# A change to a kernel

A Trainium2 kernel in raw Bass for eight cores. Each change is traced through the code before it is run; then its result is given, and at the end why.

## The inputs

From the reference program:

~~~python
D_MODEL = 1024
BATCH = 2
SEQ = 16384
DEPTH = 2
DEC_BATCH = 8
DEC_SEQ = 16
PAST_LEN = 1024
CHUNK = 64
WINDOW = 128
N_WIN_CHUNKS = WINDOW // CHUNK
HEAD_DIM = 64
N_Q_HEADS = 8
N_KV_HEADS = 2
GROUP = N_Q_HEADS // N_KV_HEADS
ATTN_WIDTH = N_Q_HEADS * HEAD_DIM
KV_WIDTH = N_KV_HEADS * HEAD_DIM
POOL_WINDOWS = (2, 4, 8, 16)
N_POOL_GROUPS = 4
POOL_WIDTH = 512
POOL_GROUP_DIM = POOL_WIDTH // N_POOL_GROUPS
POOL_MAXW = max(POOL_WINDOWS)
POOL_HIST = POOL_MAXW - 1
N_BRANCHES = 2
IN_WIDTH = ATTN_WIDTH + 2 * KV_WIDTH + POOL_WIDTH + N_BRANCHES * D_MODEL
D_FF = 2816
CONV_WIDTH = 3
CONV_HIST = CONV_WIDTH - 1
EPS = 1e-6
NEG_INF = -1e30
kernel_name = "hybrid_streaming_swa_pool_convffn_step"
def setup_inputs(seed: int = 0) -> dict:
    key = jax.random.key(seed)
    ks = jax.random.split(key, 24)
    def nrm(k, shape, scale):
        return jax.random.normal(k, shape, jnp.float32) * scale
    return {
        'x_prompt': nrm(ks[0], (BATCH, SEQ, D_MODEL), 1.0),
        'x_sample': nrm(ks[1], (DEC_BATCH, DEC_SEQ, D_MODEL), 1.0),
        'cache_k': nrm(ks[2], (DEPTH, DEC_BATCH, WINDOW, N_KV_HEADS, HEAD_DIM), 1.0),
        'cache_v': nrm(ks[3], (DEPTH, DEC_BATCH, WINDOW, N_KV_HEADS, HEAD_DIM), 1.0),
        'state_pool': nrm(ks[4], (DEPTH, DEC_BATCH, POOL_HIST, POOL_WIDTH), 1.0),
        'state_conv': nrm(ks[5], (DEPTH, DEC_BATCH, CONV_HIST, 2 * D_FF), 1.0),
        'norm_mix': 1.0 + nrm(ks[6], (DEPTH, D_MODEL), 0.05),
        'w_in': nrm(ks[7], (DEPTH, D_MODEL, IN_WIDTH), D_MODEL ** -0.5),
        'q_norm': 1.0 + nrm(ks[8], (DEPTH, HEAD_DIM), 0.05),
        'k_norm': 1.0 + nrm(ks[9], (DEPTH, HEAD_DIM), 0.05),
        'sinks': nrm(ks[10], (DEPTH, N_Q_HEADS), 1.0),
        'w_pool': nrm(ks[11], (DEPTH, N_POOL_GROUPS, POOL_GROUP_DIM, POOL_GROUP_DIM), POOL_GROUP_DIM ** -0.5),
        'pool_scale': 1.0 + nrm(ks[12], (DEPTH, POOL_WIDTH), 0.05),
        'w_br_attn': nrm(ks[13], (DEPTH, ATTN_WIDTH, D_MODEL), ATTN_WIDTH ** -0.5),
        'w_br_pool': nrm(ks[14], (DEPTH, POOL_WIDTH, D_MODEL), POOL_WIDTH ** -0.5),
        'gate_bias': nrm(ks[15], (DEPTH, N_BRANCHES, D_MODEL), 0.01),
        'w_out': nrm(ks[16], (DEPTH, D_MODEL, D_MODEL), D_MODEL ** -0.5),
        'norm_ffn': 1.0 + nrm(ks[17], (DEPTH, D_MODEL), 0.05),
        'w_up': nrm(ks[18], (DEPTH, D_MODEL, 2 * D_FF), D_MODEL ** -0.5),
        'conv_w': nrm(ks[19], (DEPTH, CONV_WIDTH, 2 * D_FF), CONV_WIDTH ** -0.5),
        'conv_b': nrm(ks[20], (DEPTH, 2 * D_FF), 0.01),
        'w_down': nrm(ks[21], (DEPTH, D_FF, D_MODEL), D_FF ** -0.5),
    }
~~~

## The kernel

This version passes the check below. Parts that the changes do not touch are left out, as marked.

~~~python
from contextlib import ExitStack
import numpy as np
import concourse.bass as bass
import concourse.mybir as mybir
from concourse.bass_utils import run_bass_kernel_spmd
F32 = mybir.dt.float32
BF16 = mybir.dt.bfloat16
ACTF = mybir.ActivationFunctionType
ALU = mybir.AluOpType
NCORES = 8
D = 1024
KT = 8
OWN = 4096
HALO = 384
TS = 16
TP = HALO + OWN
TT = TP + TS
# ... lines 18 to 22 left out
NXS = 4
# ... lines 24 to 26 left out
class _Op:
    __slots__ = ("eng", "fn", "reads", "writes", "kind", "stream", "is_output", "eidx", "sidx",
                 "waits", "signal", "sig", "K", "epoch", "gidx", "chain", "alias",
                 "preds", "after", "succ", "left", "cost", "table", "size", "shared", "start", "end")
class _Probe:
# ... lines 32 to 34 left out
        self.ins = ()
        self.kw = {}
    def _take(self, what, kw, *names):
        self.what, self.out, self.ins, self.kw = what, kw["out"], [kw[n] for n in names if n in kw], kw
# ... lines 39 to 54 left out
    def dma_start(self, **kw):
        self._take("dma", kw, "in_")
    def memset(self, out, value):
        self._take("memset", {"out": out})
def _free(ap):
# ... lines 60 to 66 stand in the diff
    n = _free(p.out)
    op.table, op.size, op.shared = None, 0, False
    psum = any(r[0:2] == "ps" and r[2:].isdigit() for r in op.reads)
    if op.kind == "dma":
        op.size = max(int(np.prod(x.shape)) * (4 if x.dtype == F32 else 2) for x in (p.out, p.ins[0]))
        return 600.0 if op.eng == "pool" else 50.0
    if op.eng == "pe":
        if p.what == "transpose":
            return 56.0
        n = _free(p.ins[1])
# ... lines 77 to 83 stand in the diff
    if op.eng == "dve":
        op.shared = len(p.ins) == 2 and not psum
        if p.what == "tensor_copy" and p.ins[0].dtype == BF16:
            return n * 0.5 + 160
        return n / 0.96 + 165
    op.shared = True
    return n * (2.2 if p.what == "tensor_tensor" else 1.0) + 100
class Sched:
    ENGS = ["pe", "act", "dve", "pool", "sp"]
    def __init__(self, nc, es, nsem=4):
# ... lines 94 to 105 left out
        self.over = {}
# ... lines 107 to 119 left out
        o.chain = None
        self.ops.append(o)
        return o
    def dma(self, eng, fn, reads=(), writes=(), stream=None, is_output=False, chain=None):
        o = self.op(eng, fn, reads, writes)
        o.chain = chain
        o.kind = "dma"
        o.stream = stream
        o.is_output = is_output
        if stream not in self.stream_sem:
            self.stream_sem[stream] = self.es.enter_context(self.nc.semaphore(f"dsem_{stream}"))
            self.stream_cnt[stream] = 0
        o.sidx = self.stream_cnt[stream]
        self.stream_cnt[stream] += 1
        if is_output:
            self.out_streams.add(stream)
        return o
    def _edges(self):
# ... lines 138 to 140 left out
        for op in self.ops:
# ... lines 142 to 157 left out
            if op.kind == "dma":
# ... lines 159 to 163 left out
                while c is not None:
                    deps.pop(c, None)
                    c = c.chain
# ... lines 167 to 172 left out
    def arrange(self):
        self._edges()
        since = {e: [] for e in self.ENGS}
        for op in self.ops:
            op.cost = _estimate(op)
            op.succ = []
            op.after = [] if op.chain is None else [op.chain]
# ... lines 180 to 182 left out
            else:
                since[op.eng].append(op)
        for op in self.ops:
            op.left = len(op.preds) + len(op.after)
            for p in op.preds + op.after:
# ... lines 188 to 194 stand in the diff
            for p in op.preds:
                if p.kind != "dma" and p.eng == "pe" and op.eng == "pe":
                    t = max(t, p.start + p.cost)
                else:
                    t = max(t, p.end + (TO_PE if op.eng == "pe" else TO_OTHER))
# ... lines 200 to 205 stand in the diff
        order = []
        while len(order) < len(self.ops):
            t, e = min((max(free[e], min(x[0] for x in pend[e])), i) for i, e in enumerate(self.ENGS) if pend[e])
            e = self.ENGS[e]
            pick = min((x for x in pend[e] if x[0] <= t), key=lambda x: x[1])
            pend[e].remove(pick)
            op = pick[2]
            if op.table is not None and op.table != table:
                t += TABLE
                table = op.table
            op.start = t
            if op.shared:
                t = max(t, lock["pool" if e == "dve" else "dve"])
                lock[e] = t + op.cost
# ... lines 220 to 227 stand in the diff
                if q.left == 0:
                    released(q)
        self.ops = sorted(order, key=lambda o: (o.start, o.gidx))
    def _analyze(self):
# ... lines 232 to 236 left out
        for op in self.ops:
            deps = {}
            for r in op.reads:
                w = last_writer.get(r)
                if w is not None:
                    deps[w] = "raw"
                if r.startswith("ps"):
                    for rd in readers.get(r, ()):
                        if rd.eng != op.eng and rd not in deps:
                            deps[rd] = "rar"
            for wr in op.writes:
                w = last_writer.get(wr)
                if w is not None and w not in deps:
                    deps[w] = "waw"
                for rd in readers.get(wr, ()):
# ... lines 252 to 278 left out
            for Dp, t in deps.items():
# ... lines 280 to 289 left out
                cur = need.get(key)
# ... lines 291 to 304 left out
        for e in self.ENGS:
            for op in eng_ops[e]:
                if op.kind == "dma":
                    op.sig = (self.stream_sem[op.stream], 16 * (op.sidx + 1), 16)
                elif op.signal:
                    sem = self.eng_sems[e][op.epoch % self.nsem]
                    c = cnt.get(id(sem), 0) + 1
# ... lines 312 to 314 left out
    def emit(self):
# ... lines 316 to 318 left out
        def run(eh, name):
            for op in eng_ops[name]:
                for Dp in op.waits:
                    eh.wait_ge(Dp.sig[0], Dp.sig[1])
                ins = op.fn(eh)
                if op.sig is not None:
                    ins.then_inc(op.sig[0], op.sig[2])
# ... lines 326 to 328 left out
        with nc.Block() as block:
            @block.tensor
            def _(e):
                run(e, "pe")
            @block.scalar
            def _(e):
                run(e, "act")
            @block.vector
            def _(e):
                run(e, "dve")
            @block.gpsimd
            def _(e):
                run(e, "pool")
            @block.sync
            def _(e):
                run(e, "sp")
class Banks:
# ... lines 346 to 349 left out
        self.busy = set()
    def get(self):
        free = [b for b in range(self.n) if b not in self.busy]
        b = min(free, key=lambda x: self.rel[x])
        self.busy.add(b)
        return b
# ... lines 356 to 362 left out
    def put(self, *bs):
        for b in bs:
            self.clock += 1
            self.busy.discard(b)
            self.rel[b] = self.clock
# ... lines 368 to 373 left out
def build_nc():
    nc = bass.Bass("TRN2", target_bir_lowering=False)
    def din(name, shape, dt=F32):
        return nc.dram_tensor(name, list(shape), dt, kind="ExternalInput").ap()
    def dout(name, shape, dt=F32):
        return nc.dram_tensor(name, list(shape), dt, kind="ExternalOutput").ap()
# ... lines 380 to 404 left out
    xm = [nc.dram_tensor(f"xm{l}", [KT, 128, TT], F32, kind="Internal").ap() for l in range(2)]
    x1 = nc.dram_tensor("x1", [KT, 128, TT], F32, kind="Internal").ap()
    wb = nc.dram_tensor("wb", [2 * NU, 128, 4096], BF16, kind="Internal").ap()
    es = ExitStack()
    with es:
        S = Sched(nc, es)
        PB = Banks()
# ... lines 412 to 414 left out
        def alloc(name, shape, dt, phase="c"):
            n = int(np.prod(shape[1:])) * (4 if dt == F32 else 2)
# ... lines 417 to 419 left out
            t = nc.alloc_sbuf_tensor_at(name, list(shape), dt, offset=off)
            return t, off
        def sb(name, shape, dt):
            return alloc(name, shape, dt)[0]
        pv = sb("pv", [128, 2 * PVL], F32)
        hgb = sb("hgb", [128, 32], F32)
        esink = sb("esink", [128, 16], F32)
        epst = sb("epst", [128, 1], F32)
        hvt = sb("hvt", [128, 1], F32)
        invc = sb("invc_s", [128, 4, 16], F32)
        bones = sb("bones_s", [128, 128], BF16)
        ones = sb("ones_s", [128, 128], BF16)
        ident = sb("ident_s", [128, 128], BF16)
# ... lines 433 to 438 stand in the diff
        place["f"] = U0
        offs = {}
        def su(phase, name, shape, dt, res=None):
            t, off = alloc(name, shape, dt, phase)
            offs[name] = (phase, off)
            if res is None:
                res = [(name, 0, int(np.prod(shape[1:])) * (4 if dt == F32 else 2))]
            for (r, lo, hi) in res:
                S.region(r, off + lo, off + hi, phase)
            return t
# ... lines 449 to 467 left out
        def rows(name, n, size):
            return [(f"{name}{j}", j * size, (j + 1) * size) for j in range(n)]
        def over(name, base, delta, shape, dt, phase, res):
            off = offs[base][1] + delta
            t = nc.alloc_sbuf_tensor_at(name, list(shape), dt, offset=off)
            for (r, lo, hi) in res:
                S.region(r, off + lo, off + hi, phase)
            return t
        xn1 = su("m", "xn1", [128, KT, 512], BF16, rows("xn1_", KT, 1024))
        xn = [xn0, xn1]
# ... lines 478 to 484 stand in the diff
        Vw = [su("m", f"Vw{i}", [128, 4, 2, 66], BF16, rows(f"Vw{i}_", 4, 264)) for i in range(2)]
        pinb = [su("m", f"pinb{i}", [128, 528], F32, [(f"pinb{i}h", 0, 64), (f"pinb{i}", 64, 2112)]) for i in range(3)]
        win = [su("m", f"win{i}", [128, 528], F32) for i in range(2)]
        atok = [su("m", f"atok{i}", [128, 512], BF16) for i in range(2)]
        atok32 = over("atok32", "atok0", 0, [128, 512], F32, "b", [("atok32", 0, 2048)])
# ... lines 490 to 492 left out
        srt = [over(f"srt{i}", f"tg0{i}", 0, [128, 512], F32, "b", [(f"srt{i}", 0, 2048)]) for i in range(2)]
        sq = [over(f"sq{i}", f"tg1{i}", 0, [128, 512], BF16, "b", [(f"sq{i}", 0, 1024)]) for i in range(2)]
# ... lines 495 to 499 left out
        kg0 = su("m", "kg0", [128, HALO + TS], BF16)
        Vg0 = su("m", "Vg0", [128, 3, 2, 66], BF16, rows("Vg0_", 3, 264))
        Vsam = su("m", "Vsam", [128, 2, 66], BF16)
        o32 = su("m", "o32", [128, 128], F32)
        kn32s = su("m", "kn32s", [128, TS], F32)
        pss = su("m", "pss", [128, 4, 16], F32)
        phist = su("m", "phist", [128, 4, 16], F32, rows("ph", 4, 64))
        kn32p = su("m", "kn32p", [128, 128], F32)
        xnS = su("m", "xnS", [128, KT, 18], BF16, rows("xnS_", KT, 36))
        qS = su("m", "qS", [128, 4, 18], BF16)
        aTS = su("m", "aTS", [128, 4, 18], BF16)
# ... lines 511 to 518 stand in the diff
        xE = over("xE", "mixT", 4096, [128, KT, NE], BF16, "e", rows("xE_", KT, 2 * NE))
        dE = over("dE", "kn32p", 0, [128, 4, NE], BF16, "e", rows("dE", 4, 2 * NE))
        pS0, wS00, wS01 = [over(n, "tg01", 512 * i, [128, 4, 32], F32, "s", [(n, 0, 512)]) for i, n in enumerate(("pS0", "wS00", "wS01"))]
        wS0 = [wS00, wS01]
        q1 = over("q1", "w_out1", 0, [128, 4, 512], BF16, "s", rows("q1_", 4, 1024))
        onesf = over("onesf", "tg00", 0, [128, 128], F32, "s", [("onesf", 0, 512)])
        XG = 272
        xg0 = over("xg0", "mixT", 8192 - KT * XG * 2, [128, KT, XG], BF16, "g", rows("xg0_", KT, XG * 2))
        assert place["f"] <= offs["mixT"][1] + 8192 - KT * XG * 2, place
        psb = es.enter_context(nc.psum_tensor("psb", [128, 8, 512], F32))
        def pr(*bs):
            return [f"ps{b}" for b in bs]
# ... lines 531 to 534 left out
        def mm(out, lhsT, rhs, start, stop, reads, writes):
            S.op("pe", lambda e: e.matmul(out=out, lhsT=lhsT, rhs=rhs, start=start, stop=stop), reads=reads, writes=writes)
        def act(out, in_, func, reads, writes, **kw):
            S.op("act", lambda e: e.activation(out=out, in_=in_, func=func, **kw), reads=reads, writes=writes)
        def tt(eng, out, a, b, op, reads, writes):
            S.op(eng, lambda e: e.tensor_tensor(out=out, in0=a, in1=b, op=op), reads=reads, writes=writes)
        def stt(out, a, s, b, op0, op1, reads, writes):
            S.op("dve", lambda e: e.scalar_tensor_tensor(out=out, in0=a, scalar=s, in1=b, op0=op0, op1=op1),
                 reads=reads, writes=writes)
        def copy(eng, out, in_, reads, writes):
            S.op(eng, lambda e: e.tensor_copy(out=out, in_=in_), reads=reads, writes=writes)
        def dma(out, in_, reads, writes, stream, is_output=False, eng="sp", chain=None):
            return S.dma(eng, lambda e: e.dma_start(out=out, in_=in_), reads=reads, writes=writes, stream=stream,
                         is_output=is_output, chain=chain)
# ... lines 549 to 551 left out
        def load_first(n, after=()):
            i = UIDX[n]
            sz = UNITS[i][1]
            st = f"wf{wseq['n'] % NWS}"
            wseq["n"] += 1
            h = sz // 2
            c = dma(wt[n][:, 0:h], wun[i, :, 0:h], list(after), wres(n), st, eng="pool")
            dma(wt[n][:, h:sz], wun[i, :, h:sz], [], wres(n), st, eng="pool", chain=c)
        def load_w(l, *ns):
            for n in ns:
                i = l * NU + UIDX[n]
                sz = UNITS[UIDX[n]][1]
                st = f"w{wseq['n'] % NWS}"
                wseq["n"] += 1
                dma(wt[n][:, 0:sz], wb[i, :, 0:sz], [f"wb{i}"], wres(n), st, eng="act")
# ... lines 567 to 573 left out
        xst = {"n": 0}
        def xload(src, src_res, pair, segs, zero=None):
# ... lines 576 to 578 left out
            for (a, b, t) in segs:
                c = dma(xs[i][:, :, a:b], src[2 * pair:2 * pair + 2, :, t:t + b - a].rearrange("k p t -> p k t"),
                        src_res(pair, t, b - a), [f"xs{i}"], f"xs{i}", chain=c)
            if zero is not None:
                S.op("pool", lambda e: e.memset(xs[i][:, :, zero[0]:zero[1]], 0.0), writes=[f"xs{i}"])
# ... lines 584 to 586 left out
        chunks = {"xm0": [], "xm1": [], "x1": []}
        def res_of(nm):
            def f(pair, t, n):
                out = []
                for (lo, hi, tag) in chunks[nm]:
                    if t < hi and lo < t + n:
                        out.append(f"{nm}_{tag}_{pair}")
                assert out
                return out
            return f
        class NormJob:
            def __init__(self, src, src_res, segs, dst, dres, l, ni, zero=None, lead0=0, keep=None):
                self.keep = keep
                self.src, self.src_res, self.segs, self.dst, self.dres = src, src_res, segs, dst, dres
                self.l, self.ni, self.zero, self.lead0 = l, ni, zero, lead0
# ... lines 602 to 608 stand in the diff
                    A, B = self.A, self.B
                    if packed is not None:
                        src = packed[p, :, :, A:B]
                    else:
                        (a, b, c), = self.segs
                        src = self.src[2 * p:2 * p + 2, :, c:c + b - a].rearrange("k p t -> p k t")
                    dma(t[:, 2 * p:2 * p + 2, A:B], src, list(after), [f"{nm}{p}"], f"{nm}{p}")
                    return
# ... lines 617 to 650 stand in the diff
                    bk = self.bk
                else:
                    bk = PB.get()
                    mm(psb[:, bk, A:B], ones[:, :], nhl[:, 0, A:B], True, False, ["nh", "ones"], pr(bk))
                    mm(psb[:, bk, A:B], ones[:, :], nhl[:, 1, A:B], False, True, ["nl", "ones"], pr(bk))
                self.bk = bk
                act(psb[:, bk, A:B], psb[:, bk, A:B], ACTF.Ln, pr(bk) + ["epst"], pr(bk), bias=epst[:, 0:1], scale=1.0)
                act(psb[:, bk, A:B], psb[:, bk, A:B], ACTF.Exp, pr(bk), pr(bk), scale=-0.5)
            def scale(self, p):
                A, B = self.A, self.B
                if self.keep is not None:
                    X, o, xr = self.keep[0], 2 * p, f"{self.keep[1]}{p}"
                else:
                    i = self.slot[p]
                    X, o, xr = xs[i], 0, f"xs{i}"
                if p == 0 and self.lead0:
                    S.op("dve", lambda e: e.memset(self.dst[:, :, 0:self.lead0], 0.0), writes=[f"{self.dres}_{k}" for k in range(KT)])
                for h in range(2):
                    k = 2 * p + h
                    stt(self.dst[:, k, A:B], X[:, o + h, A:B], pvc(self.l, OFF_G[self.ni] + k, 1), psb[:, self.bk, A:B], ALU.mult, ALU.mult,
                        [xr, "pv"] + pr(self.bk), [f"{self.dres}_{k}"])
                if p == 3:
                    PB.put(self.bk)
            def loads(self):
                for p in range(4):
                    self.load(p)
# ... lines 677 to 690 left out
        def mixer_groups(l):
            gs = []
# ... lines 693 to 767 left out
        def qk_job(l, G, w, wr, c, a, gain_off, dests):
            bk = PB.get()
            X, xr = G.X
# ... lines 771 to 781 left out
        def b_keys(l, G):
# ... lines 783 to 788 left out
            qk_job(l, G, wv("kv", 8), "w_kv", 0, 0, OFF_GK, kd)
        def b_values(l, G, lo=0, hi=9):
            X, xr = G.X
            vb, vr = G.kv[2:4]
            vt = [(c, 128, vb[:, t, :, 0:64], f"{vr}{t}", t) for t, c in enumerate(G.tiles)]
            if G.samp is not None:
                vt.append((G.samp, TS, Vsam[0:TS, :, 0:64], "Vsam", None))
            for (c, n, dst, rn, t) in vt[lo:hi]:
                v_tile(X, xr, c, n, dst, rn, vs_o[l, 128 - TS:128, :] if t is None else vo_o[l] if G.last and t == 3 else None)
        def b_pool(l, G, j):
            X, xr = G.X
            wp = wv("pin", 8)
            P0 = 0 if G.own else G.C0 - 16
            bk = PB.get()
            for k in range(KT):
                mm(psb[:, bk, P0:G.N], wp[:, k, j * 128:(j + 1) * 128], X[:, k, P0:G.N], k == 0, k == KT - 1, ["w_pin", f"{xr}_{k}"], pr(bk))
            r = pst["n"] % 3
            pst["n"] += 1
            pb, ph = f"pinb{r}", f"pinb{r}h"
            en = ast["eng"]
            if G.own:
                act(pinb[r][:, 16:528], psb[:, bk, 0:512], ACTF.Copy, pr(bk), [pb])
                copy(en, pinb[r][:, 0:16], phist[:, j, :], [f"ph{j}"], [ph])
                n = 512
# ... lines 813 to 823 stand in the diff
            for i in range(4):
                d, lo = 1 << i, (2 << i) - 1
                dst, dr = wS0[i % 2], f"wS0{i % 2}"
                tt("dve", dst[:, i:4, lo:32], cur[:, i:4, lo:32], cur[:, i:4, lo - d:32 - d], ALU.add, [cr], [dr])
                stt(G.eD[0][:, i, G.samp - G.off:G.samp - G.off + TS], dst[:, i, 16:32], 1.0 / (2 << i), pS0[:, i, 16:32], ALU.mult,
                    ALU.subtract, [dr, "pS0"], [G.eD[1][i]])
                cur, cr = dst, dr
        def b_query(l, G, j):
            qk_job(l, G, wv("q", 8), "w_q", j, G.C0, OFF_GQ, [(G.C0, G.N, G.q[0][:, j, G.C0:G.N], G.q[1][j])])
        def b_stores(l, G):
            if G.samp is not None:
# ... lines 835 to 839 left out
        def stage_B(l, G, fill=()):
            fill = list(fill)
            def filler():
                if fill:
                    for s in fill.pop(0):
# ... lines 845 to 868 left out
        def stage_B_small(l, G):
            X, xr = G.X
            wkv, wq, wp = wv("kv", 8), wv("q", 8), wv("pin", 8)
            C0, N, P0 = G.C0, G.N, G.C0 - 16
# ... lines 873 to 890 left out
            cur, cr = pS, pn
            for i in range(4):
                d, lo = 1 << i, (2 << i) - 1
                dst, dr = wS[i % 2], f"win{i % 2}"
                tt("pool", dst[:, i:4, lo:W], cur[:, i:4, lo:W], cur[:, i:4, lo - d:W - d], ALU.add, cr, [dr])
                cur, cr = dst, [dr]
# ... lines 897 to 908 left out
            act(sq[s][:, 0:4 * nq], psb[:, bk, 0:4 * nq], ACTF.Square, pr(bk), [f"sq{s}"])
# ... lines 910 to 912 left out
            for t, c in enumerate(G.tiles):
                v_tile(X, xr, c, 128, Vg0[:, t, :, 0:64], f"Vg0_{t}", None)
            v_tile(X, xr, G.samp, TS, Vsam[0:TS, :, 0:64], "Vsam", vs_o[l, 128 - TS:128, :])
            qk_flush()
            copy("dve", xnS[:, :, :], X[:, :, C0:N], [f"{xr}_{k}" for k in range(KT)], [f"xnS_{k}" for k in range(KT)])
        def window(G, j, r, n, col, bk, b0):
            w = 2 << j
            ds = [1 << s for s in range(j + 1)]
            cur, cr = pinb[r], f"pinb{r}"
            rd = [cr, cr + "h"]
            for i, d in enumerate(ds):
                lo = 16 - sum(ds[i + 1:])
                dst, dr = win[i % 2], f"win{i % 2}"
                tt(ast["eng"], dst[:, lo:16 + n], cur[:, lo:16 + n], cur[:, lo - d:16 + n - d], ALU.add, rd, [dr])
                cur, cr = dst, dr
                rd = [cr]
# ... lines 929 to 940 stand in the diff
            pi = ast["n"] % 2
            a["pi"] = pi
            a["ab"] = ast["n"] % 2
            ast["n"] += 1
            for X, ((kx, kr), nk) in enumerate(((a["kp"], 128), (a["kc"], a["nkc"]))):
                b = PB.pair()
                for g in range(2):
                    mm(psb[0:nk, b + g, 0:4 * n].rearrange("p (h q) -> p h q", h=4), kx[g * 64:(g + 1) * 64, 0:nk],
                       G.q[0][g * 64:(g + 1) * 64, 0:4, col - G.qo:col - G.qo + n], True, True, [kr] + G.q[1], pr(b + g))
                act(psb[0:nk, b:b + 2, 0:4 * n], psb[0:nk, b:b + 2, 0:4 * n], ACTF.Exp, pr(b, b + 1), pr(b, b + 1), scale=0.125)
                tt("dve", PT[pi][0:nk, X, 0:8 * n].rearrange("p (g h q) -> p g h q", g=2, h=4),
                   psb[0:nk, b:b + 2, 0:4 * n].rearrange("p g (h q) -> p g h q", h=4),
                   expAB[X][0:nk, :, q0:q0 + n].rearrange("p (g h) q -> p g h q", g=2), ALU.mult,
                   pr(b, b + 1) + [f"exp{X}"], [f"PT{pi}_{X}"])
                PB.put(b, b + 1)
        def att_PV(l, G, a):
# ... lines 957 to 960 left out
            b = PB.pair()
# ... lines 962 to 976 left out
        def att_T(l, G, a):
            n, col, ab = a["n"], a["col"], a["ab"]
# ... lines 979 to 985 left out
        def att_steps(l, *Gs):
            A = [(G, a) for G in Gs for a in G.att]
# ... lines 988 to 999 left out
        def stage_E(l, G, m):
            C0, N = G.C0, G.N
            X, xr = G.eX
# ... lines 1003 to 1011 left out
            for a in range(2):
                b = PB.get()
                bG.append(b)
                for k in range(KT):
                    mm(psb[:, b, C0:N], wg[:, k, a * 256 + mi * 128:a * 256 + (mi + 1) * 128], X[:, k, C0 - O:N - O], k == 0, k == KT - 1,
                       [wgr, f"{xr}_{k}"], pr(b))
            for a in (1, 0):
                b = PB.get()
                bY.insert(0, b)
                for k in range(4):
                    mm(psb[:, b, C0:N], wbr[a][:, k, m * 128:(m + 1) * 128], src[a][0][:, k, C0 - O:N - O], k == 0, k == 3,
                       src[a][1] + (["w_bra"] if a == 0 else [f"w_brp{k}"]), pr(b))
            for a in range(2):
                act(tg[a][r][:, C0:N], psb[:, bG[a], C0:N], ACTF.Tanh, pr(bG[a]) + ["hgb"], [f"tg{a}{r}"],
                    bias=hgb[:, l * 16 + a * 8 + m:l * 16 + a * 8 + m + 1], scale=0.5)
            stt(psb[:, bY[1], C0:N], tg[1][r][:, C0:N], 1.0, psb[:, bY[1], C0:N], ALU.add, ALU.mult, pr(bY[1]) + [f"tg1{r}"], pr(bY[1]))
            stt(tg[0][r][:, C0:N], tg[0][r][:, C0:N], 1.0, psb[:, bY[0], C0:N], ALU.add, ALU.mult, pr(bY[0]) + [f"tg0{r}"], [f"tg0{r}"])
            tt("dve", G.eM[0][:, m, C0 - O:N - O], tg[0][r][:, C0:N], psb[:, bY[1], C0:N], ALU.add, [f"tg0{r}"] + pr(bY[1]), [f"{G.eM[1]}{m}"])
            PB.put(*bG, *bY)
        def out_mm(w, wr, c, src, sres, ks, K, bk, C0, N, O=0):
            for k in ks:
                mm(psb[:, bk, C0:N], w(k)[:, c * 128:(c + 1) * 128], src[:, k, C0 - O:N - O], k == 0, k == K - 1, [wr(k), f"{sres}{k}"], pr(bk))
        def stage_F(l, G):
# ... lines 1035 to 1043 stand in the diff
                parts = (range(0, 7), range(7, 8)) if h == 0 else (range(0, 8),)
                for ks in parts:
                    for c in range(4):
# ... lines 1047 to 1052 stand in the diff
                    PB.put(bks[c])
                    if hh == 1:
                        d = None
                        for (a, b, t) in G.rsegs:
                            d = dma(xm[l][2 * p:2 * p + 2, :, t:t + b - a].rearrange("k p t -> p k t"), xs[i][:, :, a:b],
                                [f"xs{i}"], [f"xm{l}_{G.i}_{p}"], f"xs{i}", True, chain=d)
            for (a, b, t) in G.rsegs:
                chunks[f"xm{l}"].append((t, t + b - a, f"{G.i}"))
        def ffn_groups(l):
            first = 192 if l == 0 else HALO
            total = TP - first + TS + 2
            n = -(-total // NFG)
            n += n % 2
            gs = []
            t = first
            for i in range(NFG):
# ... lines 1069 to 1071 left out
                g.samp = i == 0
                g.last = i == NFG - 1
                g.n = min(n - (TS + 2 if g.samp else 0), TP - t)
                g.NN = g.n + (TS + 2 if g.samp else 0)
# ... lines 1076 to 1134 left out
        def ffn_down(l, g, before_batch, extra=None):
# ... lines 1136 to 1138 left out
            def rload(p):
                slots[p] = xload(xm[l], res_of(f"xm{l}"), p, g.osegs)
            w = lambda k: wt[f"dn{k // 4}"][:, (k % 4) * 1024:(k % 4 + 1) * 1024]
            wr = lambda k: f"w_dn{k // 4}"
            for h in range(2):
                bks = [PB.get() for _ in range(4)]
# ... lines 1145 to 1166 left out
                for c in range(4):
                    p, hh = h * 2 + c // 2, c % 2
                    i = slots[p]
                    cuts = []
                    if l == 0 and g.t0 < HALO:
                        nh = min(HALO - g.t0, g.n)
# ... lines 1173 to 1199 left out
        def mix_norm(l, G, keep=None):
            src, sr = (xT, res_none) if l == 0 else (x1, res_of("x1"))
            return NormJob(src, sr, G.nsegs, G.X[0], G.X[1], l, 0, lead0=G.lead0, keep=keep)
        def fold_pool(l, g):
            br = wv("brp", 4)
            bks = [PB.get(), PB.get()]
# ... lines 1206 to 1215 left out
        nj1 = mix_norm(0, mg[0][1], keep=(xst1, "xst1_", None))
        wraw = [(atok32[:, :], "atok32"), (atok32[:, :], "atok32")]
        def tables(l, after=()):
# ... lines 1219 to 1231 left out
        def pool_map(l):
            for g in range(4):
                S.op("dve", lambda e, l=l, g=g: e.tensor_scalar(out=wpt[l][:, g * 128:(g + 1) * 128], in0=wraw[l][0][:, g * 128:(g + 1) * 128],
                                                                scalar1=pvc(l, OFF_PS + g, 1), scalar2=None, op0=ALU.mult),
                     reads=[wraw[l][1], "pv"], writes=[f"wpt{l}"])
        G0, G1, G2 = mg[0][0:3]
        nj2 = mix_norm(0, G2)
# ... lines 1239 to 1244 stand in the diff
        for (t, r, v) in ((onesf, "onesf", 1.0 / D), (epst, "epst", EPS), (ones, "ones", 1.0 / D), (bones, "bones", 0.0)):
# ... lines 1246 to 1256 stand in the diff
            load_first(n)
        for p in range(4):
            nj0.stat(p)
        nj0.root()
# ... lines 1261 to 1263 left out
        copy("dve", pS0[:, :, 0:16], sph[:, :, :], ["sph"], ["pS0"])
        for j in range(4):
            b_pool(0, G0, 3 - j)
        for p in range(4):
            nj1.stat(p)
        nj2.loads()
        copy("dve", xE[:, :, :], xn0[:, :, G0.C0:G0.N], [f"xn0_{k}" for k in range(KT)], [f"xE_{k}" for k in range(KT)])
        nj1.root()
        nj1.scales()
# ... lines 1273 to 1276 left out
        for l in range(2):
            act(esink[:, l * 8:(l + 1) * 8], pvc(l, OFF_SK, 8), ACTF.Exp, ["pv"], ["esink"])
            S.op("dve", lambda e, l=l: e.tensor_scalar(out=hgb[:, l * 16:(l + 1) * 16], in0=pvc(l, OFF_GB, 16), scalar1=0.5, scalar2=None,
                                                       op0=ALU.mult), reads=["pv"], writes=["hgb"])
# ... lines 1281 to 1284 left out
        for j in range(4):
            b_pool(0, G1, 3 - j)
            b_query(0, G1, j)
            nj2.stat(j)
            if j > 0:
# ... lines 1290 to 1296 stand in the diff
        for l in range(2):
            dma(vs_o[l, 0:128 - TS, :], cv_d[l, TS:128].rearrange("s g d -> s (g d)"), [], [], "misc_out", True)
            dma(kcp_o[l], cktm_d[l, TS:128, :], [], [], "misc_out", True)
        FFN_AFTER = {0: ["up2"], 1: ["up3"], 2: ["up4"], 3: ["up5"]}
        MIX_AFTER = {i: [n] for i, (n, _) in enumerate(MIX_UNITS)}
# ... lines 1302 to 1304 left out
        for l in range(2):
            S.epoch += 1
            gs, fs = mg[l], fg[l]
            if l == 0:
                nj2.root()
                nj2.scales()
                stage_B(0, G2, steps0[0:5])
                load_first("out1")
                for g in range(4):
                    fold_pool(0, g)
                for st in steps0[5]:
                    st()
                assert len(steps0) == 6
# ... lines 1318 to 1323 stand in the diff
                stage_B(1, gs[1], att_steps(1, gs[0]))
                stage_B(1, gs[2], merged(att_steps(1, gs[1]), folds))
                i0 = 1
            for i in range(i0, len(gs)):
                G = gs[i]
                S.epoch += 1
                Gs = [G] if not (l == 1 and i == 1) else [G, gs[0]]
                nxt = gs[i + 1] if i + 1 < len(gs) else None
                if l == 0 and i == 0:
                    job = None
                elif i + 2 < len(gs):
                    job = mix_norm(l, gs[i + 2])
                elif i + 1 == len(gs):
                    job = ffn_norm(l, fs[0])
                else:
                    job = None
                steps = att_steps(l, nxt) if nxt is not None and not (l == 0 and i == 0) else []
                if nxt is None:
                    load_w(l, "up0", "up1")
                if job is not None:
                    job.loads()
                for m in range(KT):
# ... lines 1346 to 1350 left out
                    if m in (1, 3, 5) and i > 0 and nxt is not None:
                        cast_next()
                    if job is not None:
                        if 1 <= m <= 4:
# ... lines 1355 to 1373 stand in the diff
            for i, g in enumerate(fs):
                S.epoch += 1
                end = g.last and l == 0
                first = None
                if i + 1 < NFG:
                    job = ffn_norm(l, fs[i + 1])
                elif l == 0:
                    first, job = mix_norm(1, mg[1][0]), mix_norm(1, mg[1][1])
# ... lines 1382 to 1389 stand in the diff
                        if j == 0:
                            first.loads()
                        if 1 <= j <= 4:
# ... lines 1393 to 1399 stand in the diff
                    if job is not None:
                        if j == 9:
                            job.loads()
                        if j in (11, 13, 15, 17):
                            job.stat((j - 11) // 2)
                        if j == 18:
                            job.stat_end()
# ... lines 1407 to 1414 stand in the diff
                        job.scales()
                ffn_down(l, g, before, mix_norm(1, mg[1][2]) if end else None)
        assert not castq
        S.emit()
    return nc
def _fm(a, k):
    C = a.shape[1]
    return np.ascontiguousarray(a.reshape(k, 128, C).transpose(1, 0, 2)).reshape(128, k * C)
def _pack_units(w_in, w_br_attn, w_br_pool, w_out, w_up, w_down):
    out = np.zeros((2 * NU, 128, 4096), np.float32)
    def put(l, n, a):
        out[l * NU + UIDX[n], :, 0:a.shape[1]] = a
    for l in range(2):
        wi = w_in[l]
        put(l, "kv", _fm(wi[:, 512:768], 8))
        q = wi[:, 0:512].reshape(1024, 2, 4, 64).transpose(0, 2, 1, 3).reshape(1024, 512)
        put(l, "q", _fm(q, 8))
        put(l, "pin", _fm(wi[:, 768:1280], 8))
        for mp in range(4):
            g0 = wi[:, 1280 + mp * 256: 1280 + (mp + 1) * 256]
            g1 = wi[:, 2304 + mp * 256: 2304 + (mp + 1) * 256]
            put(l, f"eg{mp}", _fm(np.concatenate([g0, g1], axis=1), 8))
        put(l, "bra", _fm(w_br_attn[l], 4))
# ... lines 1438 to 1444 left out
        for i in range(6):
            rows = w_down[l][i * 512:(i + 1) * 512]
# ... lines 1447 to 1482 left out
def kernel(x_prompt, x_sample, cache_k, cache_v, state_pool, state_conv,
# ... lines 1484 to 1491 left out
    B = x_prompt.shape[0]
# ... lines 1493 to 1544 left out
~~~

## The check

Each version is built for the chip and then run in the instruction-level simulator with its race detector on. The run must end, and the outputs must be finite and agree with the reference within bounds. A version can fail by a data race, a semaphore race, a deadlock, NaN or inf, wrong values, a read of memory that it has not written, or a refusal by the build. The simulator fills memory that was never written with NaN and refuses most reads of bytes that still belong to an earlier tile.

## Change 1, to the kernel above

~~~diff
--- before.py
+++ after.py
@@ -60,7 +60,7 @@
     return int(np.prod(ap.shape[1:]))
 TABLE_OF = {ACTF.Gelu: "gelu", ACTF.Tanh: "tanh", ACTF.Ln: "log", ACTF.Exp: "log"}
 TO_PE, TO_OTHER, DRAIN, TABLE = 144, 100, 160, 1280
-DMA_START, DMA_END, DMA_RATE = 1400, 600, 300.0
+DMA_START, DMA_END, DMA_RATE = 1400, 600, 280.0
 def _estimate(op):
     p = _Probe()
     op.fn(p)
@@ -77,7 +77,7 @@
         if p.ins[1].dtype == F32:
             return n * 4 / 2.4
         c = max(n / 2.4 + 2.5, 25.0)
-        return c / 2 if p.ins[0].shape[0] == 64 and n >= 256 else c
+        return c * 0.76 if p.ins[0].shape[0] == 64 and n >= 256 else c
     if op.eng == "act":
         op.table = TABLE_OF.get(p.kw["func"])
         return n * 0.835 + (260 if psum and "bias" in p.kw else 165)
@@ -188,7 +188,7 @@
                 p.succ.append(op)
         free = {e: 0.0 for e in self.ENGS}
         pend = {e: [] for e in self.ENGS}
-        table, served = None, 0.0
+        table, busy = None, {}
         lock = {"dve": 0.0, "pool": 0.0}
         def released(op):
             t = 0.0
@@ -200,6 +200,15 @@
             for p in op.after:
                 t = max(t, p.start + p.cost)
             pend[op.eng].append((t, op.gidx, op))
+        def serve(queue, t, size):
+            t = max(t + DMA_START, busy.get(queue, 0.0))
+            ends = sorted(u for q, u in busy.items() if q != queue and u > t)
+            left = float(size)
+            while ends and t + left * (1 + len(ends)) / DMA_RATE > ends[0]:
+                left -= (ends[0] - t) * DMA_RATE / (1 + len(ends))
+                t = ends.pop(0)
+            busy[queue] = t + left * (1 + len(ends)) / DMA_RATE
+            return busy[queue] + DMA_END
         for op in self.ops:
             if op.left == 0:
                 released(op)
@@ -220,8 +229,7 @@
             free[e] = t + op.cost
             op.end = t + op.cost + (DRAIN if e == "pe" else 0)
             if op.kind == "dma":
-                served = max(free[e] + DMA_START, served) + op.size / DMA_RATE
-                op.end = served + DMA_END
+                op.end = serve(e, free[e], op.size)
             order.append(op)
             for q in op.succ:
                 q.left -= 1
@@ -433,6 +441,7 @@
         hists = [sb(f"hists{l}", [128, NCH, 2], F32) for l in range(2)]
         xs = [sb(f"xsl{i}", [128, 2, 512], F32) for i in range(NXS)]
         nhl = sb("nhl", [128, 2, 512], BF16)
+        sqx = [sb(f"sqx{i}", [128, 512], F32) for i in range(3)]
         xn0 = sb("xn0", [128, KT, 512], BF16)
         U0 = place["c"]
         place["m"] = U0
@@ -478,7 +487,6 @@
         qT = su("m", "qT", [128, 4, 512], BF16, rows("qT", 4, 1024))
         dT1 = su("m", "dT1", [128, 4, 512], BF16, rows("dT1_", 4, 1024))
         aT = [su("m", f"aT{i}", [128, 4, 512], BF16) for i in range(2)]
-        su("m", "spare", [128, 2048], F32)
         PT = [su("m", f"PT{i}", [128, 2, 1024], BF16, rows(f"PT{i}_", 2, 2048)) for i in range(2)]
         dT = [su("m", "dT0", [128, 4, 512], BF16, rows("dT0_", 4, 1024)), dT1]
         kT = [su("m", f"kT{i}", [128, 512], BF16) for i in range(2)]
@@ -511,8 +519,10 @@
         dTS = su("m", "dTS", [128, 4, 18], BF16, rows("dTS", 4, 36))
         mixS = su("m", "mixS", [128, KT, 18], BF16, rows("mixS", KT, 36))
         su("m", "padE", [128, 64], BF16)
+        resS = su("m", "resS", [128, KT, 18], F32, rows("resS", 4, 144))
+        su("m", "padF", [128, 1952], BF16)
         mixT = su("m", "mixT", [128, KT, 512], BF16, rows("mixT", KT, 1024))
-        xst0 = over("xst0", "spare", 0, [128, KT, HALO + TS], F32, "s", rows("xst0_", 4, 8 * (HALO + TS)))
+        xst0 = over("xst0", "aT0", 0, [128, KT, HALO + TS], F32, "s", rows("xst0_", 4, 8 * (HALO + TS)))
         xst1 = over("xst1", "qT", 0, [128, KT, 512], F32, "s", rows("xst1_", 4, 4096))
         NE = 194 + TS
         mixE = over("mixE", "mixT", 0, [128, KT, NE], BF16, "e", rows("mixE", KT, 2 * NE))
@@ -602,7 +612,6 @@
                 self.A = min(s[0] for s in segs)
                 self.B = max(s[1] for s in segs)
                 self.slot = {}
-                self.acc = None
             def load(self, p, after=()):
                 if self.keep is not None:
                     t, nm, packed = self.keep
@@ -617,34 +626,30 @@
                 self.slot[p] = xload(self.src, self.src_res, p, self.segs, self.zero)
             def stat(self, p):
                 A, B = self.A, self.B
-                if self.keep is not None:
-                    X, xr = self.keep[0], f"{self.keep[1]}{p}"
-                    i = xst["n"] % NXS
-                    xst["n"] += 1
-                    if self.keep[2] is None:
-                        act(xs[i][:, :, A:B], X[:, 2 * p:2 * p + 2, A:B], ACTF.Square, [xr], [f"xs{i}"])
+                for h in range(2):
+                    k = 2 * p + h
+                    if self.keep is not None:
+                        X, xr, b = self.keep[0][:, k, A:B], f"{self.keep[1]}{p}", k % 3
                     else:
-                        act(xs[i][:, 0, A:B], X[:, 2 * p, A:B], ACTF.Square, [xr], [f"xs{i}"])
-                        tt("dve", xs[i][:, 1, A:B], X[:, 2 * p + 1, A:B], X[:, 2 * p + 1, A:B], ALU.mult, [xr, f"xs{i}"], [f"xs{i}"])
-                    if p == 0:
+                        i = self.slot[p]
+                        X, xr, b = xs[i][:, h, A:B], f"xs{i}", 0 if k == 0 else 1 + k % 2
+                    if self.keep is not None and self.keep[2] is not None and h == 1:
+                        tt("dve", sqx[b][:, A:B], X, X, ALU.mult, [xr], [f"sqx{b}"])
+                    else:
+                        act(sqx[b][:, A:B], X, ACTF.Square, [xr], [f"sqx{b}"])
+                    if self.keep is None:
+                        if k > 0:
+                            tt("pool", sqx[0][:, A:B], sqx[0][:, A:B], sqx[b][:, A:B], ALU.add, ["sqx0", f"sqx{b}"], ["sqx0"])
+                        continue
+                    if k == 0:
                         self.bk = PB.get()
-                    for h in range(2):
-                        mm(psb[:, self.bk, A:B], onesf[:, :], xs[i][:, h, A:B], p == 0 and h == 0, p == 3 and h == 1,
-                           ["onesf", f"xs{i}"], pr(self.bk))
-                    return
-                i = self.slot[p]
-                act(xs[i][:, :, A:B], xs[i][:, :, A:B], ACTF.Square, [f"xs{i}"], [f"xs{i}"])
-                if p > 0:
-                    a = self.acc
-                    tt("pool", xs[i][:, :, A:B], xs[a][:, :, A:B], xs[i][:, :, A:B], ALU.add, [f"xs{a}", f"xs{i}"], [f"xs{i}"])
-                self.acc = i
+                    mm(psb[:, self.bk, A:B], onesf[:, :], sqx[b][:, A:B], k == 0, k == KT - 1, ["onesf", f"sqx{b}"], pr(self.bk))
             def stat_end(self):
                 if self.keep is not None:
                     return
-                A, B, a = self.A, self.B, self.acc
-                tt("pool", xs[a][:, 0, A:B], xs[a][:, 0, A:B], xs[a][:, 1, A:B], ALU.add, [f"xs{a}"], [f"xs{a}"])
-                copy("pool", nhl[:, 0, A:B], xs[a][:, 0, A:B], [f"xs{a}"], ["nh"])
-                tt("pool", nhl[:, 1, A:B], xs[a][:, 0, A:B], nhl[:, 0, A:B], ALU.subtract, [f"xs{a}", "nh"], ["nl"])
+                A, B = self.A, self.B
+                copy("pool", nhl[:, 0, A:B], sqx[0][:, A:B], ["sqx0"], ["nh"])
+                tt("pool", nhl[:, 1, A:B], sqx[0][:, A:B], nhl[:, 0, A:B], ALU.subtract, ["sqx0", "nh"], ["nl"])
             def root(self):
                 A, B = self.A, self.B
                 if self.keep is not None:
@@ -813,11 +818,14 @@
             else:
                 n = G.PE - G.C0
                 act(pinb[r][:, 0:16 + n], psb[:, bk, P0:G.PE], ACTF.Copy, pr(bk), [pb, ph])
+            if G.i < 3 and G.samp is None:
+                PB.put(bk)
             window(G, j, r, n, G.C0, bk, 0 if G.own else G.C0)
             copy(en, phist[:, j, :], pinb[r][:, n:n + 16], [pb, ph], [f"ph{j}"])
             if G.samp is not None:
                 act(pS0[:, j, 16:32], psb[:, bk, G.samp:G.samp + TS], ACTF.Copy, pr(bk), ["pS0"])
-            PB.put(bk)
+            if not (G.i < 3 and G.samp is None):
+                PB.put(bk)
         def b_pool_sample(G):
             copy("dve", pss[:, :, :], pS0[:, :, 16:32], ["pS0"], ["pss"])
             cur, cr = pS0, "pS0"
@@ -929,12 +937,13 @@
             dr = G.eD[1][j]
             col = col - G.off
             c0 = 0
+            flat = G.i < 3 and G.samp is None
             if G.own and G.i == 1:
                 tt("dve", cur[:, 16:32], cur[:, 16:32], invc[:, j, :], ALU.mult, [cr, "invc"], [cr])
-                tt("dve", G.eD[0][:, j, col:col + 16], cur[:, 16:32], psb[:, bk, b0:b0 + 16], ALU.subtract, [cr] + pr(bk), [dr])
+                tt("dve", G.eD[0][:, j, col:col + 16], cur[:, 16:32], pinb[r][:, 16:32], ALU.subtract, [cr, f"pinb{r}"], [dr])
                 c0 = 16
-            stt(G.eD[0][:, j, col + c0:col + n], cur[:, 16 + c0:16 + n], 1.0 / w, psb[:, bk, b0 + c0:b0 + n], ALU.mult, ALU.subtract,
-                [cr] + pr(bk), [dr])
+            stt(G.eD[0][:, j, col + c0:col + n], cur[:, 16 + c0:16 + n], 1.0 / w, pinb[r][:, 16 + c0:16 + n] if flat else psb[:, bk, b0 + c0:b0 + n], ALU.mult, ALU.subtract,
+                [cr] + ([f"pinb{r}"] if flat else pr(bk)), [dr])
         ast = {"n": 0, "eng": "pool"}
         def att_S(l, G, a):
             n, col, q0 = a["n"], a["col"], a["q0"]
@@ -1035,9 +1044,11 @@
             C0, N = G.C0, G.N
             src, sr = (xT, res_none) if l == 0 else (x1, res_of("x1"))
             slots = {}
+            own = l == 1 and not G.own
             def rload(p):
                 slots[p] = xload(src, sr, p, G.rsegs)
-            rload(0); rload(1); rload(2); rload(3)
+            if not own:
+                rload(0); rload(1); rload(2); rload(3)
             for h in range(2):
                 w = wv(f"out{h}", 8)
                 bks = [PB.get() for _ in range(4)]
@@ -1047,6 +1058,16 @@
                         out_mm(lambda k: w[:, k, :], lambda k: f"w_out{h}", c, G.eM[0], G.eM[1], ks, KT, bks[c], C0, N, G.off)
                 for c in range(4):
                     p, hh = h * 2 + c // 2, c % 2
+                    if own:
+                        stt(resS[:, 2 * p + hh, :], psb[:, bks[c], C0:N], 0.5, resS[:, 2 * p + hh, :], ALU.mult, ALU.add,
+                            pr(bks[c]) + [f"resS{p}"], [f"resS{p}"])
+                        PB.put(bks[c])
+                        if hh == 1:
+                            d = None
+                            for (a, b, t) in G.rsegs:
+                                d = dma(xm[l][2 * p:2 * p + 2, :, t:t + b - a].rearrange("k p t -> p k t"),
+                                        resS[:, 2 * p:2 * p + 2, a - C0:b - C0], [f"resS{p}"], [f"xm{l}_{G.i}_{p}"], f"resS{p}", True, chain=d)
+                        continue
                     i = slots[p]
                     stt(xs[i][:, hh, C0:N], psb[:, bks[c], C0:N], 0.5, xs[i][:, hh, C0:N], ALU.mult, ALU.add,
                         pr(bks[c]) + [f"xs{i}"], [f"xs{i}"])
@@ -1239,6 +1260,7 @@
         ast["eng"] = "dve"
         nj0.loads()
         dma(pv[:], pvec, [], ["pv"], "c0")
+        nj1.loads()
         dma(hvt[:], hv_d, [], ["hvt"], "c1")
         dma(invc[:], invc_d, [], ["invc"], "c4")
         dma(sph[:], sph_d[0], [], ["sph"], "c5")
@@ -1246,11 +1268,9 @@
             S.op("dve", lambda e, t=t, v=v: e.memset(t[:], v), writes=[r])
         for h in range(2):
             S.op("dve", lambda e, h=h: e.memset(bones[h * 64:(h + 1) * 64, h * 64:(h + 1) * 64], 1.0 / 64), writes=["bones"])
-        load_first("kv", ["xst0_1"])
+        load_first("kv")
         load_first("pin")
         load_first("q")
-        for p in range(4):
-            nj1.load(p, ["w_kv"])
         dma(ident[:], ident_d, [], ["ident"], "c_ident", eng="pool")
         tables(0, ["w_pin"])
         for n in ("brp", "bra", "eg0", "eg1", "eg2", "eg3", "out0"):
@@ -1290,7 +1310,6 @@
                 for st in steps0.pop(0):
                     st()
         nj2.stat_end()
-        nj2.loads()
         b_stores(0, G0)
         for l in range(2):
             dma(hists[l][:], scT_d[l], [], [f"hists{l}"], "c5")
@@ -1318,6 +1337,11 @@
                 i0 = 0
             else:
                 tables(1)
+                for p in range(4):
+                    d = None
+                    for (a, b, t) in gs[0].rsegs:
+                        d = dma(resS[:, 2 * p:2 * p + 2, a - gs[0].C0:b - gs[0].C0], x1[2 * p:2 * p + 2, :, t:t + b - a].rearrange("k p t -> p k t"),
+                                res_of("x1")(p, t, b - a), [f"resS{p}"], f"resS{p}", chain=d)
                 stage_B_small(1, gs[0])
                 pool_map(1)
                 folds = [[]] + [[lambda g=g: fold_pool(1, g)] for g in range(4)]
@@ -1355,19 +1379,13 @@
                             job.stat(m - 1)
                         if m == 5:
                             job.stat_end()
-                        if m == 6:
-                            job.loads()
                     if nxt is None and m % 2 == 1:
                         load_w(l, *FFN_AFTER[m // 2])
-                if nxt is None:
-                    load_w(l, "up6", "up7")
                 if job is not None:
                     job.root()
                     job.scales()
                 for g in Gs:
                     stage_F(l, g)
-                if nxt is None:
-                    load_w(l, "up8", "up9", "up10")
                 if i + 2 < len(gs) and not (l == 0 and i == 0):
                     stage_B(l, gs[i + 2])
             ffn_corr(l)
@@ -1382,8 +1400,10 @@
                 else:
                     job = None
                 def mid(j):
-                    if i == 0 and j % 2 == 0 and j < 12:
-                        load_w(l, f"dn{j // 2}")
+                    if i == 0 and j % 2 == 0 and j < 10:
+                        load_w(l, f"up{6 + j // 2}")
+                    if i == 0 and j % 2 == 0 and j >= 10:
+                        load_w(l, f"dn{j // 2 - 5}")
                     if l == 0 and 0 < i < 8 and j in (2, 6, 10):
                         cast_next()
                     if first is not None:
@@ -1393,7 +1413,6 @@
                             first.stat(j - 1)
                         if j == 5:
                             first.stat_end()
-                            first.loads()
                         if j == 7:
                             first.root()
                             first.scales()
@@ -1407,8 +1426,6 @@
                     if end and j % 2 == 1:
                         load_w(1, *MIX_AFTER[j // 2])
                 ffn_up(l, g, mid)
-                if job is not None:
-                    job.loads()
                 def before():
                     if job is not None:
                         job.root()
~~~

### Trace

1. The diff in order.
   - `DMA_RATE`, the 64-row matmul estimate and `serve`: the cost model used by `arrange`.
   - `sqx`: three [128,512] F32 tiles in the common area.
   - `spare` (8192 bytes) goes; `resS` and `padF` come.
   - `xst0` moves from `"spare"` to `"aT0"`.
   - `stat`/`stat_end` square into `sqx` instead of into `xs`.
   - `b_pool`/`window` read `pinb` and free the bank early for some groups.
   - `stage_F` gets an `own` path over `resS`.
   - The prologue loads `nj1` right after `nj0` and drops two `after` lists.
   - The second `loads()` of each job is removed.
   - `up6` to `up10` and `dn*` loads move into `mid`.

2. Cost model. `serve` starts at `max(t + DMA_START, busy.get(queue, 0.0))` and shares the rate with other queues. For one queue, `ends` is empty and the end is t + size/280. With two, `left` shrinks until the first end is passed. Each `ends.pop(0)` shortens the list, so the loop ends. These numbers set only the order; `arrange` respects `preds` and `after`. No deadlock comes from here, because emission follows a topological order.

3. `sqx` in the non-keep path. k=0: b=0, `act` writes `sqx0`. k=1: b=1+1=2. k=2: b=1. k=7: b=2. The adds on pool read `sqx0` and `sqx{b}` and write `sqx0`, all named. Both operands are F32 in SBUF, legal for GpSimd. `stat_end` reads `sqx0`. Could two jobs hold `sqx0` open together? `first` ends at j=5 and `job` starts at j=11; `nj1.stat` is complete before `nj2.stat(0)`. Closed in the printed lines.

4. `sqx` in the keep path. k=0..7 uses b=0,1,2,0,1,2,0,1. Each write of `sqx{b}` follows the matmul that read it, through the WAR edge on the name. `start` is k==0 and `stop` is k==7, in one bank. Closed.

5. Removed second loads. `scale` reads `xs[self.slot[p]]`. Formerly the slot was squared in place and had to be reloaded. Now `xs` keeps x. With NXS=4 the job holds all four slots until `scales`. In the mixer loop `job.scales()` precedes `stage_F`'s `rload`, so no fifth `xload` intervenes. In the FFN, loads at j==9 and scales in `before`; the old late `loads()` also had to survive until `before`. The lines inside `ffn_down` that place `rload` are left out, but the requirement there is unchanged.

6. `nj2`: loads follow `nj1.stat`, which no longer advances `xst["n"]`; `nj2.scales()` comes at the start of l=0. The slots stand. Closed.

7. `window` with `flat`. `pinb[r][:, 16+c0:16+n]` holds the `ACTF.Copy` of the bank at columns c0..n, because own groups write `[16:528]` from `[0:512]`. For a non-own group `P0 = C0 - 16`, so column 16 is `C0`. The same numbers in F32. The bank goes back before `window`, which for `flat` has no bank read left. The in0/in1 operands are both SBUF with partition start 0. Closed.

8. `resS`: shape [128,8,18], 576 bytes, rows of 144 per pair, matching 2·18·4. `a - C0` indexes 0..18. Loaded before `stage_B_small`, accumulated in `stage_F`, stored on the same stream `resS{p}`. The store reads what the stt wrote, under the same name. It is loaded from `x1` segments named by `res_of("x1")`. Closed.

9. Weight loads in `mid`. i=0, j=0,2,4,6,8 give `up6`..`up10`; j=10..20 give `dn0`..`dn5`. The user of `up6` comes later in `ffn_up` than the first steps; those lines are left out, and names order a load against its reader if it is issued first.

10. Placement of `xst0`. Sizes in bytes from `qT`: `qT` 4·512·2 = 4096 at 0, `dT1` 4096 at 4096, `aT0` 4096 at 8192, `aT1` 4096 at 12288. The removed `spare` stood at 16384. `PT0` now starts at 16384, `PT1` at 20480.
    - `xst1 = over("xst1", "qT", 0, [128, KT, 512], F32, ...)` covers 8·512·4 = 16384 bytes: 0..16384, rows of 4096.
    - `xst0` covers 8·400·4 = 12800 bytes. It used to be 16384..29184, just after `xst1`. Now it is 8192..20992.
    
    The overlap is 8192..16384. `xst1_2` (8192..12288) lies on `xst0_0` (8192..11392) and part of `xst0_1`; `xst1_3` (12288..16384) lies on `xst0_1` and `xst0_2`.

11. Are the two live together? The prologue issues `nj0.loads()`, `pv`, then `nj1.loads()`, and only afterwards `nj0.stat(p)`, `nj0.root()` and the scaling. So `nj1`'s DMAs to `xst1_2` and `xst1_3` are issued while `xst0_0..2` still wait to be read. The before version also put `load_first("kv", ["xst0_1"])` and `nj1.load(p, ["w_kv"])` in the path; both delays are gone.

12. Does anything order the two writes? The DMAs declare `xst0_{p}` and `xst1_{p}`, with streams of the same names, so no name or semaphore is shared. Both regions are registered with phase `"s"`. The body of `region` is left out, so whether overlaps inside one phase become alias edges is not printed. The phase argument suits a tracker that relates regions of different phases. Without such an edge, both DMAs go out on sp with no wait. The Trainium skill's DMA page states that two DMAs through the same engine are not ordered in their writes, and only a completion semaphore orders them. The `ACTF.Square` reads of `xst0_0` wait only for stream `xst0_0`, while the `xst1_2` DMA writes those bytes.

13. The other branch: if same-phase overlaps were tracked, the `xst1` load would wait for `xst0`'s load, but `nj0.stat` would still be traced after it, and could read `nj1`'s data. That is a race, and can give wrong values. Either branch is broken; an overlap assertion would be a refusal.

14. Forecast. The colliding placement of `xst0` with `xst1` is certain from the printed sizes. The most likely first report is a race between the DMA writes into `xst1_2`/`xst1_3` and the accesses of `xst0_0..2`. Wrong values rank next.

Verdict before the run: it fails with a data race (chance of passing: 5 in 100).

### Result

The version failed with a data race.

~~~text
RaceCondition: Single-core race (core 0)
WRITE(xst1_157) without proper synchronization with prior op WRITE(xst0_156) that updates dsem_xst0_0 to 16, but this WRITE only waited on dsem_xst0_0 >= 0. Both are SDMA packets (numbered per (queue, engine) ring, over the whole run, in the order their producers registered them): prior is packets on HWDGE queue of SP (qSPDynamicHW) engines 0,1,2,3,4,5,6,7,8,9,10,11,12,13,14,15 (#0 on engine 0); current is packets on HWDGE queue of SP (qSPDynamicHW) engines 0,1,2,3,4,5,6,7,8,9,10,11,12,13,14,15 (#7 on engine 0): same ring (engine 0), but no packet from #0 up to (not including) #7 carries DMB o [cut]
Prior Instruction I-35159 :  SP DMACopy out=[dt.float32@xst0_156_set:[[3200, 128], [1, 800]]] in=[dt.float32@x0p_set:[[800, 128], [1, 800]]] queue=qSPDynamicHW mode=Copy oob_is_err=True cce_op=AluOpType.bypass single_packet=False ant_dge_precooked=True  update:S[dsem_xst0_0]+=16
Current Instruction I-35166 :  SP DMACopy out=[dt.float32@xst1_157_set+2048:[[4096, 128], [512, 2], [1, 512]]] in=[dt.float32@xT_set+2302336:[[4496, 128], [575488, 2], [1, 512]]] queue=qSPDynamicHW mode=Copy oob_is_err=True cce_op=AluOpType.bypass single_packet=False ant_dge_precooked=True  update:S[dsem_xst1_2]+=16
~~~

## Trying a fix

Steps 10 to 12 found it: `xst1_157` at element 2048 is byte 8192, where `xst0_156` now starts; stream `dsem_xst1_2` never waits for `dsem_xst0_0`. `xst0` needs 12800 bytes clear of `xst1`; basing it on `PT0`, its former relative offset 16384, supplies them and keeps both early loads.

~~~diff
--- before.py
+++ after.py
@@ -523,5 +523,5 @@
         su("m", "padF", [128, 1952], BF16)
         mixT = su("m", "mixT", [128, KT, 512], BF16, rows("mixT", KT, 1024))
-        xst0 = over("xst0", "aT0", 0, [128, KT, HALO + TS], F32, "s", rows("xst0_", 4, 8 * (HALO + TS)))
+        xst0 = over("xst0", "PT0", 0, [128, KT, HALO + TS], F32, "s", rows("xst0_", 4, 8 * (HALO + TS)))
         xst1 = over("xst1", "qT", 0, [128, KT, 512], F32, "s", rows("xst1_", 4, 4096))
         NE = 194 + TS
~~~

Counted from `qT`, `xst1` ends at 16384, and `xst0` now takes 16384 to 29184, so the two prologue loads share no byte. It adds no space. The new neighbours are `dT0` and the first 512 bytes of `kT0`, of phase "m"; the earlier version already laid `xst0` over `PT0` that way, so the tracker likely orders their first writes. A second fault in left-out lines remains the main risk. Chance of passing: 88 in 100.

The patched version passed the check.

The run confirms that basing `xst0` on `PT0` passes the simulator; the patched version was not run on a chip. The patch cures the fault, adds no order between the two prologue loads, and keeps the change's other lines. The bytes of `PT0`, `PT1` and `dT0` and the first 512 bytes of `kT0` now lie under `xst0`, where before only `spare`, `PT0` and the first 512 bytes of `PT1` did; that the tracker orders their first writes was a guess at the left-out body of `region`, which the pass supports but does not print.

## Why change 1 failed

The rule that decides the case is on the Trainium skill's DMA page and in the trace's step 12: a later DMA's write is not ordered after an earlier DMA's write by going through the same engine, and a wait on the earlier one's completion semaphore, directly or through work that waited on it, gives the order.

Before the change, `spare` protected these lines, because it began where `xst1` ended; the removed `["xst0_1"]` and `["w_kv"]` were not what kept the bytes apart. A chip can be harmed: a wait that ordered only the two writes would still let the load of `xst1` overwrite `xst0` before `nj0.stat` reads it.

The trace in hindsight. The forecast was right, by the true cause. Steps 10 and 11 decided it and hold. One detail of step 1 is false, without effect on the forecast: the `dn*` loads were already in `mid` and only move from j = 0..10 to j = 10..20; only `up6` to `up10` move into it.

Step 12 rested on the left-out body of `region`; the result settles that no wait was made between these two same-phase writes. Step 9 rested on left-out lines of `ffn_up`, and step 5 partly on those of `ffn_down`; the patched version keeps those edits and passes, which supports both in the simulator. Step 13's wrong values, the ordered case, were not run; the patched version lacks that fault, since its `xst0` and `xst1` are disjoint.

To carry over. When an overlay is moved to a new base, add up its byte range against every other tile that can be live at the same time. Where two share bytes, the later one's write must come after the earlier one's write and after its last read. Here, separate resource names in one phase gave no wait between DMAs that share bytes.
